# A change to a kernel

A Trainium2 kernel in raw Bass. Each change is traced through the code before it is run; then its result is given, and at the end why.

## The inputs

From the reference program:

~~~python
D_MODEL = 1024
BATCH = 1
SEQ = 1024
DEPTH = 1
N_MEM = 256
DN_HEADS = 4
DN_HEAD_DIM = 128
DN_CONV = 4
DN_CHUNK = 64
SA_HEADS = 4
SA_HEAD_DIM = 64
SA_KV_RANK = 128
IDX_HEADS = 8
IDX_DIM = 64
IDX_TOPK_MAX = 256
QBLOCK = 128
MEM_HEADS = 4
MEM_HEAD_DIM = 64
DN_WIDTH = DN_HEADS * DN_HEAD_DIM
SA_WIDTH = SA_HEADS * SA_HEAD_DIM
MEM_WIDTH = MEM_HEADS * MEM_HEAD_DIM
MIX_WIDTH = DN_WIDTH + SA_WIDTH + MEM_WIDTH
IN_SPLITS = (
    DN_WIDTH, DN_WIDTH, DN_WIDTH, DN_WIDTH, DN_HEADS, DN_HEADS,
    SA_WIDTH, SA_KV_RANK, SA_WIDTH, IDX_HEADS * IDX_DIM, IDX_DIM, IDX_HEADS,
    MEM_WIDTH, MEM_WIDTH,
)
IN_WIDTH = sum(IN_SPLITS)
DEEPNORM_ALPHA = (2.0 * DEPTH) ** 0.25
DEEPNORM_BETA = (8.0 * DEPTH) ** -0.25
LN_EPS = 1e-5
RMS_EPS = 1e-6
kernel_name = 'hybrid_deltanet_dsa_memory_deepnorm'
_drawn_inputs = setup_inputs
def setup_inputs(seed: int = 0) -> dict:
    key = jax.random.key(seed)
    ks = jax.random.split(key, 14)
    nrm = jax.random.normal
    x = nrm(ks[0], (BATCH, SEQ, D_MODEL), jnp.float32)
    mem = nrm(ks[1], (BATCH, N_MEM, D_MODEL), jnp.float32)
    w_in = nrm(ks[2], (DEPTH, D_MODEL, IN_WIDTH), jnp.float32) * D_MODEL ** -0.5
    v0 = 2 * DN_WIDTH
    w_in = w_in.at[:, :, v0:v0 + DN_WIDTH].multiply(DEEPNORM_BETA)
    conv_w = nrm(ks[3], (DEPTH, DN_CONV, 3 * DN_WIDTH), jnp.float32) * DN_CONV ** -0.5
    dn_a_log = jnp.log(jax.random.uniform(ks[4], (DEPTH, DN_HEADS), jnp.float32, 1.0, 16.0))
    dt = jnp.exp(jax.random.uniform(ks[5], (DEPTH, DN_HEADS), jnp.float32,
                                    float(np.log(1e-3)), float(np.log(1e-1))))
    dn_dt_bias = dt + jnp.log(-jnp.expm1(-dt))
    dn_norm_w = 1.0 + 0.02 * nrm(ks[6], (DEPTH, DN_HEAD_DIM), jnp.float32)
    kv_norm_w = 1.0 + 0.02 * nrm(ks[7], (DEPTH, SA_KV_RANK), jnp.float32)
    w_uk = nrm(ks[8], (DEPTH, SA_HEADS, SA_KV_RANK, SA_HEAD_DIM), jnp.float32) * SA_KV_RANK ** -0.5
    w_uv = nrm(ks[9], (DEPTH, SA_HEADS, SA_KV_RANK, SA_HEAD_DIM), jnp.float32) * (SA_KV_RANK ** -0.5 * DEEPNORM_BETA)
    w_mem_kv = nrm(ks[10], (DEPTH, D_MODEL, 2 * MEM_WIDTH), jnp.float32) * D_MODEL ** -0.5
    w_mem_kv = w_mem_kv.at[:, :, MEM_WIDTH:].multiply(DEEPNORM_BETA)
    w_out = nrm(ks[11], (DEPTH, MIX_WIDTH, D_MODEL), jnp.float32) * (MIX_WIDTH ** -0.5 * DEEPNORM_BETA)
    ln_g = 1.0 + 0.02 * nrm(ks[12], (DEPTH, D_MODEL), jnp.float32)
    ln_b = 0.02 * nrm(ks[13], (DEPTH, D_MODEL), jnp.float32)
    return {'x': x, 'mem': mem, 'w_in': w_in, 'conv_w': conv_w, 'dn_a_log': dn_a_log,
            'dn_dt_bias': dn_dt_bias, 'dn_norm_w': dn_norm_w, 'kv_norm_w': kv_norm_w,
            'w_uk': w_uk, 'w_uv': w_uv, 'w_mem_kv': w_mem_kv, 'w_out': w_out,
            'ln_g': ln_g, 'ln_b': ln_b}
def setup_inputs(seed=0):
    import zlib
    import numpy as np
    out = dict(_drawn_inputs(seed))
    spreads = {}
    factors = {'mem': 6.608,
     'dn_a_log': 2.915,
     'dn_norm_w': 59.472,
     'kv_norm_w': 26.665,
     'w_uk': 2.796,
     'w_mem_kv': 5.886,
     'ln_g': 8.359,
     'ln_b': 7.939}
    for name, (base, spread) in spreads.items():
        noise = np.random.default_rng([zlib.crc32(name.encode()), seed]).standard_normal(out[name].shape)
        drawn = base * np.exp(spread * noise) if base else spread * noise
        out[name] = __import__('jax').numpy.asarray(drawn.astype(out[name].dtype))
    for name, factor in factors.items():
        out[name] = (out[name] * factor).astype(out[name].dtype)
    return out
~~~

## The kernel

This version passes the check below. Parts that the changes do not touch are left out, as marked.

~~~python
from contextlib import ExitStack
import numpy as np
import concourse.bass as bass
from concourse import mybir
P = 128
SEQ, DM = 1024, 1024
NB = SEQ // P
KT = DM // P
NMEM = 256
DNH, DND = 4, 128
SAH, SAD, RANK = 4, 64, 128
IXH, IXD = 8, 64
TOPK = 256
DNW = DNH * DND
OFF, acc_ = {}, 0
for name_, width_ in (("qa", DNW), ("ka", DNW), ("va", DNW), ("za", DNW), ("ba", DNH), ("aa", DNH), ("qs", 256),
                      ("ckv", RANK), ("zs", 256), ("qi", IXH * IXD), ("ki", IXD), ("wi", IXH), ("qm", 256), ("zm", 256)):
    OFF[name_] = acc_
    acc_ += width_
ALPHA = 2.0 ** 0.25
LN_EPS, RMS_EPS = 1e-5, 1e-6
SLOPES = [2.0 ** (-8.0 * (i + 1) / SAH) for i in range(SAH)]
BIG = 1.0e30
TINY = 2.0 ** -126
N_SEL = NB - 2
FLOAT_BITS = 32
COUNT_GROUPS = ((7, 2), (6, 3), (5, 4))
NLEV = 7
BASE = 16
LEV0 = 4
N_MASKS = NLEV - LEV0
DIAG = P // BASE
LANES = NB * DIAG
DIAG_ROW = BASE * P + BASE
N_SIDE = 12
STAGED_MEM = ("kmT", "vm")
N_SLOTS = 3
BLOCK_ORDER = (3, 4, 2, 5, 1, 6, 0, 7)
PLACE = {b: n for n, b in enumerate(BLOCK_ORDER)}
XS_W = SAH * (SEQ + P)
MIXT_AT = 10240
# ... lines 42 to 45 left out
ALU = mybir.AluOpType
ACT = mybir.ActivationFunctionType
AX = mybir.AxisListType.X
C_ID, C_TRI, C_NEG, C_CAUS, C_ONE, C_LEV, C_KT = 0, 128, 256, 384, 512, 640, 640 + NLEV * 128
C_BIT = C_KT + SEQ
C_ALL = C_BIT + 32
def shape_constants():
# ... lines 53 to 58 left out
    c[:, C_ONE:C_ONE + P] = 1.0
    for i in range(NLEV):
        s = 1 << i
        c[:, C_LEV + i * P:C_LEV + (i + 1) * P] = (p // (2 * s) == f // (2 * s)) & (p % (2 * s) < s) & (f % (2 * s) >= s)
# ... lines 63 to 65 left out
def idx_chunks(b):
    w = (b + 1) * P
    return [(0, w)] if w <= 512 else [(0, w // 2), (w // 2, w)]
def score_at(b):
    return sum((i + 1) * P for i in range(2, b))
SCORE_W = score_at(NB)
N_SIDE_AHEAD = 16
SELECT_RATE = 0.665
def make_plan():
# ... lines 75 to 80 left out
    def select(n=1):
        for _ in range(n):
            if selection:
                for e in selection.pop(0):
                    add(e)
    add(("split", "ki"))
    for i in range(KT):
        add(("x", 0, i))
    add(("split", "qi0"))
    add(("kiT", 0))
    add(("split", "qi1"))
    add(("qiT", 0, 0))
    for i in range(KT):
        add(("x", 1, i))
    add(("qiT", 1, 0))
    add(("kiT", 1))
    add(("split", "qi2"))
    add(("qiT", 0, 1))
    add(("split", "qi3"))
    add(("qiT", 1, 1))
    add(("qiT", 2, 0))
    add(("split", "ckv"))
    add(("qiT", 2, 1))
    add(("qiT", 3, 0))
    add(("split", "k0"))
    add(("qiT", 3, 1))
    add(("ckvT", 0))
    add(("smallT",))
    add(("wis",))
    add(("ckvT", 1))
    add(("cTok", 0))
    add(("cTok", 1))
    def part_of(h, part, second=(), fourth=()):
        units = [[("proj", h, part, t, s)] for t in range(2) for s in range(4)]
        units[1] = [*second, *units[1]]
        units[3] = [*fourth, *units[3], ("conv", h, part, 0)]
        units[7] = [*units[7], ("conv", h, part, 1)]
        return units
    def head(h, after_k=(), after_q=(), between=(), after_v=()):
        late = list(after_v) or [[]]
        return [*part_of(h, 1), *after_k,
                *part_of(h, 0, [("silu", h, 1)]), *after_q,
                *between[:1], [("silu", h, 0)], *between[1:], *part_of(h, 2), *late[:1],
                [("silu", h, 2)], *late[1:]]
    side = [[("side", g, t, s)] for g in range(N_SIDE) for t in range(2) for s in range(4)]
    first_work = [*part_of(0, 1), [("kmT",)], [("gates",)], *part_of(0, 0, [("silu", 0, 1)]), [("vm",)], [("gate_sums",)]]
    n_units = len(first_work)
    index_tiles = [("idx", b, j, c) for b in range(2, NB) for c in range(len(idx_chunks(b))) for j in range(IXH)]
    for i, e in enumerate(index_tiles):
        add(e)
        if (n_units - len(first_work)) * len(index_tiles) < n_units * (i + 1):
            for u in first_work.pop(0):
                add(u)
    for unit in first_work:
        for u in unit:
            add(u)
    owed, silus = [0.0], [0]
    def woven(steps, todo):
        whole, at, n_units = sum(s for s in steps if not isinstance(s, tuple)), 0, len(todo)
        for s in steps:
            if isinstance(s, tuple):
                add(s)
                continue
            at += s
            while todo and n_units - len(todo) < n_units * at / whole:
                for e in todo.pop(0):
                    add(e)
                    silus[0] += e[0] == "silu"
                owed[0] += SELECT_RATE
            if silus[0] == 0:
                n = min(2 if s > 1.5 else 1, int(owed[0]))
                select(n)
                owed[0] -= n
            silus[0] = 0
        assert not todo
    def pair(kind, h, *rest):
        return [(kind, h, a, *rest) for a in range(2)]
    def keys_in(h):
        return [*pair("tok", h, 1), ("ksum", h)]
    def keys_scaled(h):
        return [*pair("GB", h), *pair("KB", h)]
    def product(h):
        return [*pair("U", h), ("diag_out", h)]
    ahead = [*keys_in(0), 1, ("knorm", 0), 1, *keys_scaled(0), 2, *pair("KBT", 0), 2, *product(0), 6, ("base", 0), 6, ("diag_back", 0), 2]
    woven(ahead, [[("silu", 0, 0)], *part_of(0, 2), *side[:1], [("silu", 0, 2)], *side[1:N_SIDE_AHEAD]])
    side = side[N_SIDE_AHEAD:]
    for h in range(DNH):
        more = h + 1 < DNH
        after = h + 1
        steps = [*pair("At", h), *pair("tok", h, 0), ("diag_load", h), 2, *pair("tok", h, 2), 2]
        for s in range(LEV0, NLEV):
            steps += [*pair("M", h, s), 3]
            if s == NLEV - 1 and more:
                steps += [("knorm", after)]
            steps += [*pair("XY", h, s), 3]
            if s == NLEV - 2 and more:
                steps += keys_in(after)
        steps += [*pair("nw", h), 1]
        for b in range(NB):
            if more:
                steps += {0: keys_scaled(after), 1: pair("KBT", after), 2: product(after), 4: [("base", after)], 6: [("diag_back", after)]}.get(b, [])
            steps += [("scanV", h, b), 1.2, ("scanS", h, b), 1]
        if more:
            work, side = head(after, (), (), side[:8], side[8:16]), side[16:]
        else:
            work, side = side, []
        woven(steps, work)
    add(("finals",))
    def scores(b, h):
        return [("sc", b, h, c) for c in range(len(idx_chunks(b)))]
    def attention(b):
        units = [[("pT", b, k)] for k in range(b + 1)] + [[("mpT", b, i)] for i in range(2)]
        units[0].append(("rinv", b))
        for k in range(b + 1):
            units[k + 2].append(("lat", b, k))
        return units
    def output(b):
        return [[("mixT", b, 0), ("mixT", b, 1)], [("mix_split", b)], [], [("y", b, 0)]]
    def normalise(b):
        return [("rstd", b), ("ln", b)]
    def merged(*queues):
        placed = sorted(((i + off) / (len(q) + off), qi, i) for qi, (off, q) in enumerate(queues) for i in range(len(q)))
        return [queues[qi][1][i] for _, qi, i in placed]
    first = BLOCK_ORDER[0]
    select(999)
    for e in [("cT", 0), ("cT", 1), ("deltanet_scale", first), ("qabs", first), *[t for h in range(SAH) for t in scores(first, h)], ("msc", first, 0), ("msc", first, 1)]:
        add(e)
    for n, b in enumerate(BLOCK_ORDER):
        queues = [(0, attention(b))]
        if n:
            before = output(BLOCK_ORDER[n - 1])
            before[2].append(("deltanet_scale", b))
            queues.append((1, before))
        if n > 1:
            for e in normalise(BLOCK_ORDER[n - 2]):
                add(e)
        if n + 1 < NB:
            nb = BLOCK_ORDER[n + 1]
            queues.append((0.5, [[("qabs", nb)], scores(nb, 0), *[scores(nb, h) for h in range(1, SAH)]]))
        if n < 2:
# ... lines 221 to 233 left out
    assert all(plan.index(("At", h - 1, 1)) < plan.index(("conv", h, 1, 0)) for h in range(1, DNH))
    assert all(plan.index(("silu", h, 1)) < plan.index(("tok", h, 0, 1)) for h in range(DNH))
    return with_splits(plan)
def group_of(e):
    k = e[0]
    if k == "qiT":
        return f"qi{e[1]}"
    if k == "proj":
        return f"{'qkv'[e[2]]}{e[1]}"
    if k == "side":
        return f"side{e[1]}"
    return {"kiT": "ki", "kmT": "mk", "vm": "mv", "ckvT": "ckv"}.get(k)
def group_order(plan):
    return list(dict.fromkeys(g for g in map(group_of, plan) if g))
def with_splits(plan):
    groups = group_order(plan)
    steps, seen, done = [], set(), {e[1] for e in plan if e[0] == "split"}
    for e in plan:
        g = group_of(e)
        if g and g not in seen:
            seen.add(g)
            for ahead in groups[len(seen):len(seen) + 1]:
                if ahead not in done and ahead not in ("mk", "mv"):
                    steps.append(("split", ahead))
                    done.add(ahead)
        steps.append(e)
    return steps
POOL_OF = {"kiT": "P", "qiT": "P", "ckvT": "P", "smallT": "P", "cTok": "P", "idx": "D", "gate_sums": "P",
           "kmT": "P", "vm": "P", "cT": "P", "GB": "D",
           "KBT": "L", "U": "L", "At": "D", "M": "D", "XY": "D", "nw": "D", "sc": "L",
           "msc": "D", "mixT": "D", "y": "L", "pT": "D", "lat": "P", "mpT": "D", "o": "P"}
def tiles_of(e):
    k = e[0]
    if k == "proj":
        return [("P", ("proj", *e[1:4]))] if e[4] == 0 else []
    if k == "side":
        return [("P", e[:3])] if e[3] == 0 else []
    if k == "lat":
# ... lines 272 to 281 left out
def group_columns():
    side = [OFF["qs"], OFF["qs"] + P, OFF["qm"], OFF["qm"] + P, *[OFF["za"] + i * P for i in range(4)],
            OFF["zs"], OFF["zs"] + P, OFF["zm"], OFF["zm"] + P]
    table = {"ki": [(OFF["ki"], IXD), (OFF["ba"], 2 * DNH), (OFF["wi"], IXH)], "ckv": [(OFF["ckv"], P)]}
    for i in range(4):
        table[f"qi{i}"] = [(OFF["qi"] + P * i, P)]
        for part in "qkv":
            table[f"{part}{i}"] = [(OFF[part + "a"] + P * i, P)]
    for i, at in enumerate(side):
        table[f"side{i}"] = [(at, P)]
    return table
N_KI = IXD + 2 * DNH + IXH
ROW_OF = {name: i for i, name in enumerate(group_columns())}
def build(nc, x, x_t, mem_t, w_groups, conv_t, dn_a_log, dn_dt_bias, dn_norm_w, kv_norm_w, wuk_t, w_uv, wmem_t, wout_t,
          ln_g, ln_b, consts, side_q, side_z, side_mem, diag_u, diag_x, diag_y, out, plan=None):
    plan = plan or make_plan()
    ctx = ExitStack()
    with ctx:
        def sb(name, cols):
            return ctx.enter_context(nc.sbuf_tensor(name, [P, cols], F32))
        def sem(name):
            return ctx.enter_context(nc.semaphore(name))
        cst = sb("cst", C_ALL)
        base = nc.sbuf_base
        sb("ring_and_x", N_SLOTS * 2048 + 2 * NB * KT * P)
        def over(name, start, cols, dtype=F32):
            return nc.alloc_sbuf_tensor_at(name, [P, cols], dtype, offset=base + 4 * start)
        ring = over("ring", 0, N_SLOTS * 2048)
        ring_r = over("ring_split", 0, N_SLOTS * 2048, F32R)
# ... lines 311 to 334 left out
        arena = sb("arena", 24 * 512)
# ... lines 336 to 371 left out
        def row(a, i):
            return arena[:, (12 * a + i) * 512:(12 * a + i + 1) * 512]
        def blk(ap, i):
            return ap[:, i * P:(i + 1) * P]
        def part_all(h, part):
            return q_odd if part == 0 and h % 2 else qkv[:, part, :].rearrange("p (a c) -> p a c", a=2)
        def part_block(h, part, b):
            return part_all(h, part)[:, b // 4, (b % 4) * P:(b % 4 + 1) * P]
        R_KBT, R_DEC, R_KBG, R_VB, R_U, R_ATT, R_X, R_Y = 1, 2, 3, 5, 6, 7, 8, 9
        R_UO, R_M1, R_NW, R_KB, R_QSQ = (1, 0), 2, 0, 8, 5
        R_KD = (4, 10)
        u_base, step_tmp = row(0, R_X)[0:LANES, 0:BASE * BASE], row(0, R_X)[0:LANES, BASE * BASE:BASE * BASE + BASE * BASE // 4]
        x_base, y_base = row(1, R_X)[0:LANES, 0:BASE * BASE], row(1, R_X)[0:LANES, BASE * BASE:2 * BASE * BASE]
        def both(i):
            return arena[:, :].rearrange("p (a c) -> p a c", a=2)[:, :, i * 512:(i + 1) * 512]
        def half_of(flat, a):
            blocks = flat.rearrange("(b r) -> b r", b=NB)[4 * a:4 * a + 4, 0:P * P]
            return blocks.rearrange("b (p c) -> p b c", p=P)
        def diagonal(flat):
            return flat.rearrange("(l r) -> l r", l=LANES)[:, 0:BASE * P].rearrange("l (k c) -> l k c", k=BASE)[:, :, 0:BASE]
        def av(at, n):
            return arena[:, at:at + n]
        def xs_of(b):
            at = 0 if PLACE[b] % 2 else XS_W - SAH * (b + 1) * P
            return av(at, SAH * (b + 1) * P).rearrange("p (h n) -> p h n", h=SAH)
# ... lines 397 to 421 left out
        banks = [ctx.enter_context(nc.psum_tensor(f"bank{i}", [P, 512], F32)) for i in range(8)]
# ... lines 423 to 425 left out
        for e in plan:
            for pool, key in tiles_of(e):
                n = count[pool]
                bank_of[key] = pools[pool][n % len(pools[pool])]
                use_of[key] = n // len(pools[pool]) + 1
                count[pool] += 1
        def ps(key):
            return banks[bank_of[key]]
        def vacated(key):
            return released_sem[bank_of[key]], use_of[key] - 1
        def first(key):
            return use_of[key] == 1
        def filled(key):
            return filled_sem[bank_of[key]], use_of[key]
        def released(key):
            return released_sem[bank_of[key]], use_of[key]
        def fill_of(key):
            return filled_sem[bank_of[key]]
        def release_of(key):
            return released_sem[bank_of[key]]
# ... lines 446 to 463 left out
        decays_scaled = sem("decays_scaled")
        keys_scaled = sem("keys_scaled")
        zeros_set = sem("zeros_set")
        diag_zeroed = sem("diag_zeroed")
# ... lines 468 to 490 left out
        keys_decayed = sem("keys_decayed")
# ... lines 492 to 495 left out
        for e in plan:
            seen[e[0]] = seen.get(e[0], 0) + 1
            order[e] = seen[e[0]]
        groups = group_order(plan)
# ... lines 500 to 502 left out
        for e in plan:
            if group_of(e):
                first_use.setdefault(group_of(e), e)
                last_use[group_of(e)] = e[:-1] if e[0] in ("proj", "side") else e
        opens = {first_use[g]: g for g in groups}
        load_need = {}
# ... lines 509 to 515 left out
        gates_back = [sem(f"gates_loaded{i}") for i in range(2)]
        staged = [e for e in plan if e[0] in STAGED_MEM or e[0] == "side" and e[3] == 3]
        staged_at = {e: i for i, e in enumerate(staged)}
        x_sem = [sem(f"x_loaded{i}") for i in range(2 * KT // 2)]
# ... lines 520 to 529 left out
        def raw(name):
            at, n = 2048 * (place_of[name] % N_SLOTS), 256 if name in ("mk", "mv") else P
            return ring[:, at:at + KT * n].rearrange("p (k n) -> p k n", k=KT)
        def w_lo(name):
            at = 2048 * (place_of[name] % N_SLOTS)
            return ring_r[:, at:at + 1024].rearrange("p (k n) -> p k n", k=KT)
        def w_hi(name):
            at = 2048 * (place_of[name] % N_SLOTS) + 1024
            return ring_r[:, at:at + 1024].rearrange("p (k n) -> p k n", k=KT)
        def out_piece(view, name):
            j = int(name[3:])
            return view[:, 2 * (j % 4):2 * (j % 4) + 2, 512 * (j // 4):512 * (j // 4) + 512]
        block = ctx.enter_context(nc.Block())
        @block.sync
        def _(sp):
            xv = x.rearrange("a (b p) c -> (a b) p c", p=P)
            ov = out.rearrange("a (b p) c -> (a b) p c", p=P)
            def load(i):
                g = groups[i]
                if i >= N_SLOTS:
                    sp.wait_ge(*filled(last_use[groups[i - N_SLOTS]]))
                from_ = wmem_t[g == "mv"] if g in ("mk", "mv") else w_groups[ROW_OF[g]]
                sp.dma_start(raw(g), from_).then_inc(loaded_sem[i % N_SLOTS], 16)
            def load_x(h, i):
                cs = slice(2 * i, 2 * i + 2)
                sp.dma_start(x_raw[:, h, cs, :], x_t[:, h, cs, :]).then_inc(x_sem[h * KT // 2 + i], 16)
# ... lines 556 to 575 left out
            for e in plan:
                i = place_of.get(opens.get(e), 0)
                if i and i + 2 < len(groups):
                    load(i + 2)
                if e in staged_at:
                    key = e[:3] if e[0] == "side" else e
                    sp.wait_ge(*released(key))
                    if e[0] == "side":
                        to = side_q[e[1]] if e[1] < 4 else side_z[e[1] - 4]
                        sp.dma_start(to[:, e[2] * 512:(e[2] + 1) * 512], stage[:, :]).then_inc(side_stored, 16)
                    else:
                        sp.dma_start(side_mem[STAGED_MEM.index(e[0])], stage[:, :]).then_inc(side_stored, 16)
                if e[0] == "diag_out":
# ... lines 589 to 596 left out
                    sp.dma_start(u_base.rearrange("l (k j) -> l k j", k=BASE), diagonal(diag_u)).then_inc(u_diag_loaded, 16)
                if e[0] == "diag_back":
                    h = e[1]
                    if h == 0:
# ... lines 601 to 621 left out
            def load_queries(n):
                cols = slice(BLOCK_ORDER[n] * P, (BLOCK_ORDER[n] + 1) * P)
                sp.dma_start(qsTv[:, n % 2], side_q[0:2, :, cols].rearrange("m p t -> p m t")).then_inc(queries_back[n % 2], 16)
                sp.dma_start(qmTv[:, n % 2], side_q[2:4, :, cols].rearrange("m p t -> p m t")).then_inc(queries_back[n % 2], 16)
            def load_gates(n):
                cols = slice(BLOCK_ORDER[n] * P, (BLOCK_ORDER[n] + 1) * P)
                sp.dma_start(zgT[:, n % 2], side_z[:, :, cols].rearrange("c p t -> p c t")).then_inc(gates_back[n % 2], 16)
# ... lines 629 to 660 left out
        def _(pe):
            def group(dst, pairs):
                for i, (w, r) in enumerate(pairs):
                    last = nc.tensor.matmul(dst, w, r, start=(i == 0), stop=(i == len(pairs) - 1))
                return last
            def project(dst, name, t, chunks):
                for c in chunks:
                    hi, lo = w_hi(name)[:, c, :], w_lo(name)[:, c, :]
                    xh, xl = x_hi[:, t, c, :], x_lo[:, t, c, :]
                    nc.tensor.matmul(dst, hi, xh, start=(c == 0), stop=False)
                    nc.tensor.matmul(dst, hi, xl, start=False, stop=False)
                    last = nc.tensor.matmul(dst, lo, xh, start=False, stop=(c == KT - 1))
                return last
            def tp(dst, src, n=P):
                return nc.tensor.transpose(dst, src, ident[0:n, 0:n])
            for e in plan:
                k = e[0]
                if k in ("kiT", "qiT", "ckvT"):
# ... lines 679 to 683 left out
                    for c in range(KT):
                        if k == "kiT" or k == "qiT" and t == 1:
                            pe.wait_ge(x_split, order["x", t, c])
                        last = project(ps(e)[:, :], group_of(e), t, (c,))
# ... lines 688 to 771 left out
                elif k == "tok":
# ... lines 773 to 779 left out
                    last.then_inc(fill_of(e), 1)
                elif k == "KBT":
                    h, a = e[1:]
                    pe.wait_ge(*released(("tok", h, a, 1)))
# ... lines 784 to 798 left out
                elif k in ("U", "At"):
                    h, a = e[1:]
                    pe.wait_ge(*released(("KBT", h, a)))
                    if not first(e):
                        pe.wait_ge(*vacated(e))
# ... lines 804 to 807 left out
                elif k == "M":
# ... lines 809 to 813 left out
                    else:
                        pe.wait_ge(*released(("XY", h, a, s - 1)))
                    if not first(e):
                        pe.wait_ge(*vacated(e))
                    for i in range(4):
                        last = nc.tensor.matmul(ps(e)[:, i * P:(i + 1) * P], blk(row(a, R_UO[s % 2]), i), blk(row(a, R_X), i), start=True, stop=True)
                    last.then_inc(fill_of(e), 1)
                elif k == "XY":
                    h, a, s = e[1:]
                    pe.wait_ge(*released(("M", h, a, s)))
# ... lines 824 to 828 left out
                    for i in range(4):
                        m1 = blk(row(a, R_M1), i)
                        if s < NLEV - 1:
                            last = nc.tensor.matmul(ps(e)[:, i * 64:(i + 1) * 64], blk(row(a, R_Y), i),
                                                    m1.rearrange("p (n t) -> p n t", t=2 * w)[:, :, 0:w], start=True, stop=True)
                        last = nc.tensor.matmul(ps(e)[:, 256 + i * 64:256 + (i + 1) * 64], m1,
                                                blk(row(a, R_Y), i).rearrange("p (n t) -> p n t", t=2 * w)[:, :, w:2 * w], start=True, stop=True)
                    last.then_inc(fill_of(e), 1)
                elif k == "nw":
                    h, a = e[1:]
                    pe.wait_ge(*released(("XY", h, a, NLEV - 1)))
                    pe.wait_ge(keys_decayed, 2 * h + a + 1)
                    if not first(e):
# ... lines 842 to 845 left out
                elif k == "scanV":
# ... lines 847 to 849 left out
                    if i == 0:
                        pe.wait_ge(*released(("nw", h, a)))
                    if not first(key):
                        pe.wait_ge(*vacated(key))
# ... lines 854 to 972 left out
        def _(dve):
            v = nc.vector
            dve_chain = ctx.enter_context(nc.semaphore("dve_chain"))
            steps = [0]
            def link(ins):
                steps[0] += 1
                ins.then_inc(dve_chain, 1)
                dve.wait_ge(dve_chain, steps[0])
            def bc(ap, n):
                return ap.unsqueeze(2).broadcast_to([P, ap.shape[1], n])
            def rep(ap, n):
                return ap.unsqueeze(1).broadcast_to([P, n, ap.shape[1]])
            def quad(ap):
                return ap.rearrange("p (b t) -> p b t", b=4)
            def scaled_by_decay(e, h, a, to):
                dve.wait_ge(*filled(e))
                dve.wait_ge(decays_scaled, 2 * h + a + 1)
                v.tensor_tensor(row(a, to), ps(e)[:, :], row(a, R_DEC), ALU.mult).then_inc(release_of(e), 1)
            def add_outputs(h, b):
                key = ("O", h, b)
                o_ = oall[:, b, h, :]
                if b == 0:
                    dve.wait_ge(*filled(key))
                    last = v.tensor_copy(o_, ps(key)[:, P:2 * P])
                else:
                    dve.wait_ge(state_outputs_ready, h * (NB - 1) + b)
                    last = v.tensor_tensor(o_, o_, ps(key)[:, P:2 * P], ALU.add)
                last.then_inc(release_of(key), 1)
# ... lines 1001 to 1007 left out
            for e in plan:
# ... lines 1009 to 1036 left out
                elif k == "qiT":
# ... lines 1038 to 1042 left out
                    last.then_inc(release_of(e), 1)
                elif k == "side" and e[1] < 4 and e[3] == 3:
                    key = e[:3]
                    dve.wait_ge(*filled(key))
# ... lines 1047 to 1129 left out
                elif k == "gate_sums":
# ... lines 1131 to 1135 left out
                    v.tensor_tensor(s_dG, s_Gt, s_G, ALU.subtract).then_inc(gate_steps_by_dve, 1)
                elif k == "cT" and e[1] == 1:
                    dve.wait_ge(*filled(e))
                    v.tensor_copy(cT[:, 512:1024], ps(e)[:, :]).then_inc(release_of(e), 1)
                elif k == "conv":
                    h, part, t = e[1:]
                    dve.wait_ge(*released(("proj", h, part, t)))
                    if (h, part, t) == (0, 1, 0):
                        dve.wait_ge(cw_sem, 16)
                    if t == 0 and part == 0 and h > 1:
                        dve.wait_ge(*filled(("O", h - 2, NB - 1)))
                    if t == 0 and part and h:
                        dve.wait_ge(*filled(("At", h - 1, 1) if part == 1 else ("tok", h - 1, 1, 2)))
                    y = part_all(h, part)[:, t, :]
# ... lines 1150 to 1163 left out
                elif k == "KB":
# ... lines 1165 to 1171 left out
                    qs_ = slice(4 * a, 4 * a + 4)
                    v.tensor_tensor(quad(row(a, R_KB)), quad(ps(key)[:, :]), bc(f_kb[:, qs_], P), ALU.mult).then_inc(keys_scaled, 1)
                    v.tensor_tensor(quad(row(a, R_KD[h % 2])), quad(ps(key)[:, :]), bc(f_kd[:, qs_], P), ALU.mult).then_inc(release_of(key), 1)
                elif k == "At":
                    h, a = e[1:]
                    scaled_by_decay(e, h, a, R_ATT)
                elif k == "tok" and e[3] == 2:
                    h, a, part = e[1:]
                    if a == 0:
                        for c in range(2):
                            dve.wait_ge(*released(("tok", h, c, 0)))
                            v.tensor_reduce(s_ssq[:, h * NB + 4 * c:h * NB + 4 * c + 4], quad(row(c, R_QSQ)), AX, ALU.add).then_inc(q_squares_summed, 1)
                    dve.wait_ge(q_squares_summed, 2 * h + a + 1)
                    dve.wait_ge(*filled(e))
                    cols = slice(h * NB + 4 * a, h * NB + 4 * a + 4)
                    v.tensor_tensor(quad(row(a, R_VB)), quad(ps(e)[:, :]), bc(s_beta[:, cols], P), ALU.mult).then_inc(release_of(e), 1)
                elif k == "GB":
                    h, a = e[1:]
                    dve.wait_ge(*filled(e))
                    v.tensor_tensor(quad(row(a, R_DEC)), quad(ps(e)[:, :]), rep(cst[:, C_NEG:C_NEG + P], 4), ALU.add).then_inc(release_of(e), 1)
                elif k == "U":
                    h, a = e[1:]
                    scaled_by_decay(e, h, a, R_U)
                elif k == "XY":
                    h, a, s = e[1:]
                    w = 1 << s
                    dve.wait_ge(*filled(e))
                    halves = "p (n t) -> p n t"
                    if s < NLEV - 1:
                        xh = row(a, R_X).rearrange(halves, t=2 * w)[:, :, 0:w]
                        v.tensor_tensor(xh, xh, ps(e)[:, 0:256].rearrange(halves, t=w), ALU.subtract)
                    yh = row(a, R_Y).rearrange(halves, t=2 * w)[:, :, w:2 * w]
                    v.tensor_tensor(yh, yh, ps(e)[:, 256:512].rearrange(halves, t=w), ALU.subtract).then_inc(release_of(e), 1)
                elif k == "scanV":
                    h, b = e[1:]
                    key = ("V", h, b)
                    dve.wait_ge(*filled(key))
                    v.tensor_copy(vnew[:, (b % 2) * P:(b % 2 + 1) * P], ps(key)[:, 0:P]).then_inc(release_of(key), 1)
                    if b:
                        add_outputs(h, b - 1)
                elif k == "scanS":
                    h, b = e[1:]
                    if b < NB - 1:
                        key = ("S", h, b)
                        dve.wait_ge(*filled(key))
                        new = dn_s[:, ((b + 1) % 2) * P:((b + 1) % 2 + 1) * P]
                        if b == 0:
                            last = v.tensor_copy(new, ps(key)[:, 0:P])
                        else:
                            last = v.scalar_tensor_tensor(new, dn_s[:, (b % 2) * P:(b % 2 + 1) * P], s_gl[:, h * NB + b:h * NB + b + 1],
                                                          ps(key)[:, 0:P], ALU.mult, ALU.add)
                        last.then_inc(release_of(key), 1)
                    if b == NB - 1:
                        add_outputs(h, b)
                elif k == "finals":
                    dve.wait_ge(kt_sem, 16)
                    v.tensor_tensor(dm01[:, 0:P], cst[:, C_KT + 7 * P:C_KT + 8 * P], cst[:, C_CAUS:C_CAUS + P], ALU.add)
                    v.tensor_copy(dm01[:, P:2 * P], cst[:, C_KT + 6 * P:C_KT + 7 * P])
                    link(v.tensor_tensor(dm01[:, 2 * P:3 * P], cst[:, C_KT + 7 * P:C_KT + 8 * P], cst[:, C_CAUS:C_CAUS + P], ALU.add))
                elif k == "dm":
                    b, stage_ = e[1:]
                    w = (b + 1) * P
                    one = slice(b - 2, b - 1)
                    d = score[:, score_at(b):score_at(b + 1)]
                    above, ties, rank = picked_above[:, 0:w], picked_ties[:, 0:w], tie_rank[:, 0:w]
                    if stage_ == 0:
                        link(v.tensor_scalar(above, d, candidate[:, one], 0.0, ALU.is_gt, ALU.add, accum_out=n_low[:, one]))
                    elif stage_ == 1:
                        link(v.tensor_scalar(ties, d, candidate[:, one], None, ALU.is_equal))
                    elif stage_ == 2:
                        v.tensor_scalar(n_off[:, one], n_low[:, one], -1.0, TOPK + 0.5, ALU.mult, ALU.add)
                        link(v.tensor_tensor_scan(rank, ties, ties, 0.0, ALU.add, ALU.max))
                    elif stage_ == 3:
                        link(v.scalar_tensor_tensor(ties, rank, n_off[:, one], ties, ALU.is_le, ALU.mult))
                    elif stage_ == 4:
                        link(v.scalar_tensor_tensor(ties, above, -1.0, ties, ALU.add, ALU.add))
                    else:
                        dve.wait_ge(kt_sem, 16)
                        kt0 = C_KT + (7 - b) * P
                        v.scalar_tensor_tensor(d, ties, BIG, cst[:, kt0:kt0 + w], ALU.mult, ALU.add).then_inc(keys_selected, 1)
                elif k == "sc":
                    b, h, c = e[1:]
                    lo, hi = idx_chunks(b)[c]
                    d = dm01[:, b * P:(2 * b + 1) * P] if b < 2 else score[:, score_at(b):score_at(b + 1)]
                    if (b, h, c) == (BLOCK_ORDER[0], 0, 0):
                        dve.wait_ge(keys_selected, N_SEL)
                    dve.wait_ge(*filled(e))
                    v.tensor_tensor_reduce(xs_of(b)[:, h, lo:hi], d[:, lo:hi], ps(e)[:, 0:hi - lo], 1.0, -3.0e38, ALU.add, ALU.max,
                                                   mxp[:, 2 * h + c:2 * h + c + 1]).then_inc(release_of(e), 1)
# ... lines 1261 to 1265 left out
                elif k == "msc":
# ... lines 1267 to 1269 left out
                    v.tensor_scalar(mmx[:, 2 * i:2 * i + 2], mmx[:, 2 * i:2 * i + 2], -0.125, None, ALU.mult).then_inc(mem_max_ready, 1)
                elif k == "pT" and e[2] % 2:
                    dve.wait_ge(*filled(e))
                    v.tensor_copy(pTb[(order[e] - 1) % 3], ps(e)[:, :]).then_inc(release_of(e), 1)
                elif k == "mpT" and e[2] == 1:
                    dve.wait_ge(*filled(e))
                    v.tensor_copy(mpT[1], ps(e)[:, :]).then_inc(release_of(e), 1)
# ... lines 1277 to 1325 left out
        def _(act):
            sc = nc.scalar
            act_chain = ctx.enter_context(nc.semaphore("act_chain"))
            steps = [0]
            def link(ins):
                steps[0] += 1
                ins.then_inc(act_chain, 1)
                act.wait_ge(act_chain, steps[0])
            def copy(dst, src, scale=1.0):
                return sc.activation(dst, src, ACT.Copy, scale=scale)
            def square_output(h, b):
                act.wait_ge(*released(("O", h, b)))
                if h or b:
                    act.wait_ge(output_squares_ready, h * NB + b)
                sc.activation(junk[:, :], oall[:, b, h, :], ACT.Square,
                              accum_out=s_oss[:, b * 4 + h:b * 4 + h + 1]).then_inc(output_squares_ready, 1)
            silu_loaded = [False]
            def exp_ln_table():
                if silu_loaded[0]:
                    sc.preload_act_table_set("natural_log_exp_and_others")
                    silu_loaded[0] = False
            sc.preload_act_table_set("natural_log_exp_and_others")
            act.wait_ge(small_constants_set, 1)
            for e in plan:
                k = e[0]
                if k in ("silu", "side"):
                    silu_loaded[0] = silu_loaded[0] or k == "silu" or e[1] >= 4 and e[3] == 3
                elif k in ("gates", "knorm", "GB", "finals"):
                    exp_ln_table()
# ... lines 1355 to 1374 left out
                elif k == "qiT":
# ... lines 1376 to 1379 left out
                    last.then_inc(query_hi_ready, 1)
                elif k == "side" and e[1] >= 4 and e[3] == 3:
                    key = e[:3]
                    act.wait_ge(*filled(key))
# ... lines 1384 to 1419 left out
                elif k == "gate_sums":
# ... lines 1421 to 1423 left out
                    sc.activation(s_gl, s_Gt, ACT.Exp).then_inc(gate_steps_by_act, 1)
                elif k == "cT" and e[1] == 0:
                    act.wait_ge(*filled(e))
                    copy(cT[:, 0:512], ps(e)[:, :]).then_inc(release_of(e), 1)
                elif k == "proj" and e[4] == 3:
                    h, part, t = e[1:4]
                    key = ("proj", h, part, t)
                    n = h * 3 + (1, 0, 2).index(part)
                    act.wait_ge(*filled(key))
                    if n and t == 0:
                        act.wait_ge(conv_done, 2 * n)
                    copy(hbuf[:, 3 + t * 512:3 + (t + 1) * 512], ps(key)[:, :]).then_inc(release_of(key), 1)
                elif k == "silu":
                    h, part = e[1:]
                    n = h * 3 + (1, 0, 2).index(part)
                    act.wait_ge(conv_done, 2 * n + 2)
                    sc.activation(part_all(h, part), part_all(h, part), ACT.Silu).then_inc(silu_done, 1)
                elif k == "tok" and e[3] == 1:
                    h, a = e[1:3]
                    if h == 0:
                        act.wait_ge(diag_zeroed, 64)
                    act.wait_ge(*filled(e))
                    sc.activation(row(a, R_KD[h % 2]), ps(e)[:, :], ACT.Square).then_inc(k_squares_ready, 1)
                elif k == "tok" and e[3] == 0:
                    h, a = e[1:3]
                    act.wait_ge(*filled(e))
# ... lines 1450 to 1455 left out
                elif k == "GB":
# ... lines 1457 to 1462 left out
                    last.then_inc(decays_ready, 1)
                elif k == "KBT":
                    h, a = e[1:]
                    act.wait_ge(*filled(e))
                    copy(row(a, R_KBT), ps(e)[:, :]).then_inc(release_of(e), 1)
                elif k == "M":
                    h, a, s = e[1:]
                    act.wait_ge(*filled(e))
                    copy(row(a, R_M1), ps(e)[:, :]).then_inc(release_of(e), 1)
                elif k == "nw":
                    h, a = e[1:]
                    act.wait_ge(*filled(e))
                    copy(row(a, R_NW), ps(e)[:, :], -1.0).then_inc(release_of(e), 1)
                elif k == "scanS":
                    h, b = e[1:]
                    if b:
                        act.wait_ge(*filled(("O", h, b)))
                        copy(oall[:, b, h, :], ps(("O", h, b))[:, 0:P], s_eG[:, h * NB + b:h * NB + b + 1]).then_inc(state_outputs_ready, 1)
                    if h or b:
                        square_output(*((h, b - 1) if b else (h - 1, NB - 1)))
                elif k == "finals":
# ... lines 1484 to 1504 left out
                elif k == "msc":
# ... lines 1506 to 1511 left out
                    last.then_inc(release_of(e), 1)
                elif k == "pT" and e[2] % 2 == 0:
                    act.wait_ge(*filled(e))
                    copy(pTb[(order[e] - 1) % 3], ps(e)[:, :]).then_inc(release_of(e), 1)
                elif k == "lat" and e[2] == e[1]:
                    key = ("lat", e[1])
                    act.wait_ge(*filled(key))
                    copy(latT, ps(key)[:, :]).then_inc(release_of(key), 1)
                elif k == "mpT" and e[2] == 0:
                    act.wait_ge(*filled(e))
                    copy(mpT[0], ps(e)[:, :]).then_inc(release_of(e), 1)
                elif k == "mixT" and e[2] == 1:
                    b = e[1]
                    act.wait_ge(*released(("mixT", b, 0)))
# ... lines 1526 to 1530 left out
                    link(sc.activation(rstd, mv[:, 1:2], ACT.Ln, bias=eps_ln))
                    sc.activation(rstd, rstd, ACT.Exp, scale=-0.5).then_inc(ln_rstd_ready, 1)
        @block.gpsimd
        def _(pool):
            g = nc.gpsimd
            pool_chain = ctx.enter_context(nc.semaphore("pool_chain"))
            steps = [0]
            def link(ins):
                steps[0] += 1
                ins.then_inc(pool_chain, 1)
                pool.wait_ge(pool_chain, steps[0])
            def rep(ap, n):
                return ap.unsqueeze(1).broadcast_to([P, n, ap.shape[1]])
            def quad(ap):
                return ap.rearrange("p (b t) -> p b t", b=4)
            def bc(ap, n):
                return ap.unsqueeze(2).broadcast_to([P, ap.shape[1], n])
            def refine(root, x, scratch):
                link(g.tensor_tensor(scratch, root, root, ALU.mult))
                link(g.tensor_tensor(scratch, scratch, x, ALU.mult))
                link(g.tensor_scalar(scratch, scratch, -0.5, 1.5, ALU.mult, ALU.add))
                return g.tensor_tensor(root, root, scratch, ALU.mult)
            def mask_level(h, a, s):
                g.tensor_tensor(quad(row(a, R_UO[s % 2])), quad(row(a, R_U)), rep(cst[:, C_LEV + s * P:C_LEV + (s + 1) * P], 4),
                                ALU.mult).then_inc(level_masked, 1)
            g.memset(both(R_KD[0]), 0.0).then_inc(zeros_set, 1)
            pool.wait_ge(c_sem, 16)
            for e in plan:
                k = e[0]
                if k == "KB":
                    h, a = e[1:]
                    cols = slice(h * NB + 4 * a, h * NB + 4 * a + 4)
                    pool.wait_ge(decays_ready, 2 * h + a + 1)
                    pool.wait_ge(inverse_norms_ready, h + 1)
                    g.tensor_tensor(quad(row(a, R_DEC)), quad(row(a, R_DEC)), bc(rs_k[:, 4 * a:4 * a + 4], P), ALU.mult).then_inc(decays_scaled, 1)
                    pool.wait_ge(keys_scaled, 2 * h + a + 1)
                    g.tensor_tensor(quad(row(a, R_KBG)), quad(row(a, R_KB)), bc(s_eG[:, cols], P), ALU.mult).then_inc(keys_decayed, 1)
                elif k == "U":
                    h, a = e[1:]
                    pool.wait_ge(*released(e))
                    mask_level(h, a, LEV0)
                elif k == "At":
                    h, a = e[1:]
                    if h:
                        pool.wait_ge(*filled(("V", h - 1, NB - 1)))
                    mask_level(h, a, LEV0 + 1)
                elif k == "M" and e[3] == LEV0 + 1:
                    h, a = e[1:3]
                    pool.wait_ge(*filled(("M", h, a, LEV0)))
                    mask_level(h, a, LEV0 + 2)
                elif k == "base":
                    h = e[1]
                    grid = "p (k j) -> p k j"
                    u3, x3, y3 = (t.rearrange(grid, j=BASE) for t in (u_base, x_base, y_base))
                    pool.wait_ge(keys_decayed, 2 * h + 2)
                    link(g.memset(x_base, 0.0))
                    link(g.memset(x_base[:, 0:BASE * BASE:BASE + 1], 1.0))
                    pool.wait_ge(u_diag_loaded, 16 * (h + 1))
                    for i in range(BASE - 1):
                        m, n = BASE - 1 - i, i + 1
                        part = step_tmp[:, 0:m * n].rearrange("p (r c) -> p r c", c=n)
                        link(g.tensor_tensor(part, u3[:, i, n:BASE].unsqueeze(2).broadcast_to([LANES, m, n]),
                                             x3[:, i, 0:n].unsqueeze(1).broadcast_to([LANES, m, n]), ALU.mult))
                        link(g.tensor_tensor(x3[:, n:BASE, 0:n], x3[:, n:BASE, 0:n], part, ALU.subtract))
                    g.tensor_copy(y3, x3.rearrange("p k j -> p j k")).then_inc(base_inverted, 1)
                elif k == "finals":
                    pool.wait_ge(query_norms_ready, 1)
                    link(g.tensor_tensor(s_tmp, s_f, s_f, ALU.mult))
                    pool.wait_ge(output_squares_ready, DNH * NB)
                    link(g.tensor_tensor(s_y, s_oss, s_tmp, ALU.mult))
                    g.tensor_scalar(s_y, s_y, 1.0 / (DND * DND), RMS_EPS, ALU.mult, ALU.add).then_inc(output_squares_scaled, 1)
                    pool.wait_ge(output_norms_ready, 1)
                    link(refine(s_orn, s_y, s_tmp))
                    link(g.tensor_scalar(s_orn, s_orn, DND ** -0.5, None, ALU.mult))
                    link(g.tensor_tensor(s_orn, s_orn, s_f, ALU.mult))
                elif k == "rstd":
                    b = e[1]
                    pool.wait_ge(ln_rstd_ready, PLACE[b] + 1)
                    link(g.tensor_scalar(s_y[:, 0:1], mv[:, 1:2], LN_EPS, None, ALU.add))
                    refine(rstd, s_y[:, 0:1], s_tmp[:, 0:1]).then_inc(ln_rstd_refined, 1)
                elif k == "deltanet_scale":
                    b = e[1]
                    if PLACE[b]:
                        pool.wait_ge(*filled(("mixT", BLOCK_ORDER[PLACE[b] - 1], 0)))
                    m = mix[:, 0:512].rearrange("p (h d) -> p h d", h=4)
                    g.tensor_tensor(m, oall[:, b, :, :], s_orn[:, 4 * b:4 * b + 4].unsqueeze(2).broadcast_to([P, 4, P]), ALU.mult).then_inc(deltanet_scaled, 1)
                elif k == "ln" and e[1] != BLOCK_ORDER[-1]:
                    b = e[1]
                    pool.wait_ge(ln_scaled, PLACE[b] + 1)
                    if PLACE[b] == 0:
                        pool.wait_ge(ln_sem, 32)
                    link(g.tensor_tensor(yres, yres, lng, ALU.mult))
                    g.tensor_tensor(yres, yres, lnb, ALU.add).then_inc(row_finished, 1)
def kernel(**inputs):
# ... lines 1625 to 1628 left out
    def by_chunks(a):
        return a.reshape(KT, P, -1).transpose(1, 0, 2)
# ... lines 1631 to 1651 left out
    for name, a in laid.items():
        a = _np.ascontiguousarray(a)
        arrays[f"in_{name}"] = a
        args.append(nc.dram_tensor(f"in_{name}", a.shape, _mybir.dt.from_np(a.dtype), kind="ExternalInput").ap())
    for name, shape in (("side_q", (4, P, SEQ)), ("side_z", (KT, P, SEQ)), ("side_mem", (2, P, 2 * NMEM)),
                        *((f"diag_{n}", (LANES * DIAG_ROW,)) for n in "uxy")):
        args.append(nc.dram_tensor(name, shape, _mybir.dt.float32, kind="Internal").ap())
    args.append(nc.dram_tensor("out_y", (1, SEQ, DM), _mybir.dt.float32, kind="ExternalOutput").ap())
# ... lines 1660 to 1663 left out
~~~

## The check

Each version is built for the chip and then run in the instruction-level simulator with its race detector on. The run must end, and the outputs must be finite and agree with the reference within bounds. A version can fail by a data race, a semaphore race, a deadlock, NaN or inf, wrong values, a read of memory that it has not written, or a refusal by the build. The simulator fills memory that was never written with NaN and refuses most reads of bytes that still belong to an earlier tile.

## Change 1, to the kernel above

~~~diff
--- before.py
+++ after.py
@@ -116,12 +116,8 @@
         units[3] = [*fourth, *units[3], ("conv", h, part, 0)]
         units[7] = [*units[7], ("conv", h, part, 1)]
         return units
-    def head(h, after_k=(), after_q=(), between=(), after_v=()):
-        late = list(after_v) or [[]]
-        return [*part_of(h, 1), *after_k,
-                *part_of(h, 0, [("silu", h, 1)]), *after_q,
-                *between[:1], [("silu", h, 0)], *between[1:], *part_of(h, 2), *late[:1],
-                [("silu", h, 2)], *late[1:]]
+    def head(h, rest):
+        return [*part_of(h, 1), *part_of(h, 0, [("silu", h, 1)]), [("silu", h, 0)], *part_of(h, 2), *rest[:1], [("silu", h, 2)], *rest[1:]]
     side = [[("side", g, t, s)] for g in range(N_SIDE) for t in range(2) for s in range(4)]
     first_work = [*part_of(0, 1), [("kmT",)], [("gates",)], *part_of(0, 0, [("silu", 0, 1)]), [("vm",)], [("gate_sums",)]]
     n_units = len(first_work)
@@ -172,16 +168,19 @@
             steps += [*pair("M", h, s), 3]
             if s == NLEV - 1 and more:
                 steps += [("knorm", after)]
-            steps += [*pair("XY", h, s), 3]
+            steps += pair("XY", h, s)
+            if s == NLEV - 1 and more:
+                steps += keys_scaled(after)
+            steps += [3]
             if s == NLEV - 2 and more:
                 steps += keys_in(after)
         steps += [*pair("nw", h), 1]
         for b in range(NB):
             if more:
-                steps += {0: keys_scaled(after), 1: pair("KBT", after), 2: product(after), 4: [("base", after)], 6: [("diag_back", after)]}.get(b, [])
+                steps += {1: pair("KBT", after), 2: product(after), 4: [("base", after)], 6: [("diag_back", after)]}.get(b, [])
             steps += [("scanV", h, b), 1.2, ("scanS", h, b), 1]
         if more:
-            work, side = head(after, (), (), side[:8], side[8:16]), side[16:]
+            work, side = head(after, side[:16]), side[16:]
         else:
             work, side = side, []
         woven(steps, work)
@@ -1207,8 +1206,6 @@
                     key = ("V", h, b)
                     dve.wait_ge(*filled(key))
                     v.tensor_copy(vnew[:, (b % 2) * P:(b % 2 + 1) * P], ps(key)[:, 0:P]).then_inc(release_of(key), 1)
-                    if b:
-                        add_outputs(h, b - 1)
                 elif k == "scanS":
                     h, b = e[1:]
                     if b < NB - 1:
@@ -1221,6 +1218,8 @@
                             last = v.scalar_tensor_tensor(new, dn_s[:, (b % 2) * P:(b % 2 + 1) * P], s_gl[:, h * NB + b:h * NB + b + 1],
                                                           ps(key)[:, 0:P], ALU.mult, ALU.add)
                         last.then_inc(release_of(key), 1)
+                    if b:
+                        add_outputs(h, b - 1)
                     if b == NB - 1:
                         add_outputs(h, b)
                 elif k == "finals":
~~~

### Trace

1. Hunks in order.
 - `head` is simplified: the 16 side units that sat partly between the q and v projections now follow v, with one before `("silu", h, 2)`.
 - `keys_scaled(after)`, meaning `GB` x2 and `KB` x2 of head h+1, moves from scan block 0 to directly after `XY` of level NLEV-1, ahead of `nw` of head h. It touches arena rows `R_DEC`=2, `R_KBG`=3, `R_KB`=8, `R_KD`=4/10, one D-pool tile per `GB`, and the semaphores `decays_ready`, `decays_scaled`, `keys_scaled`, `keys_decayed`.
 - The `{0: ...}` entry goes, and the `head` call becomes `head(after, side[:16])`.
 - On DVE, `add_outputs(h, b - 1)` moves from `scanV` to `scanS`, after the state update. It touches `oall`, the O banks and `state_outputs_ready`.

2. `head` counts. Before: 8 k units, 8 q, 1+1+7 (side, silu, side), 8 v, 1+1+7 (side, silu, side) = 42. After: 8+8+1+8+1+1+15 = 42. Side starts with 96 units, 16 go to `ahead`, leaving 80; three heads take 48 and 32 remain for head 3. Nothing is lost or doubled.

3. Is the silu of k early enough for `keys_in(after)`? The weights of `steps` for one head are 2+2, then 6 per level for levels 4, 5, 6 (18), then 1, then 8 x 2.2 = 17.6, in all 40.6. `keys_in` follows weight 16: 42 x 16/40.6 = 16.55, so 17 units are placed. `("silu", h, 1)` is in unit 9. Its fraction is unchanged, so this closes.

4. Is the v part overwritten sooner than its reader allows? `("conv", h, 2, 0)` is now in unit 17+3 = 20. DVE still waits `filled(("tok", h - 1, 1, 2))`, which is placed at weight 2. The `At` wait covers the k part. Closed by those two waits.

5. PE order for h=0 at the last level, before: M(0,a,6), XY(0,a,6), work, nw(0,0), nw(0,1), one weight of work, GB(1,0), GB(1,1). After: M, XY(0,0,6), XY(0,1,6), GB(1,0), GB(1,1), work of weight 3, nw(0,0), nw(0,1). The added window runs from weight 22 to 25, or 23 to 26 units. Three units (indices 23, 24, 25) lie in it: the last two v projections and one side unit.

6. Does `GB` of head 1 destroy row 2 while it is still `R_M1`? DVE writes `row(a, R_DEC)` after `dve.wait_ge(*filled(e))`. That fill is issued on PE after both XY(0,a,6). The Trainium skill's TensorE page states that matmuls start and complete in program order, so M1 has been read by then. ACT's copy into M1 preceded XY. Closed.

7. Does `KB` of head 1 destroy X (row 8) too soon? At s = 6 the branch `if s < NLEV - 1` is false for X, so XY reads only `R_Y` and `R_M1`; the last printed reader of X is M(0,a,6). On DVE, GB(1,a) has waited for a fill behind that M. With the finished inverse in Y, row 8 is free, provided that `nw` uses Y; its operand line is left out. Row 4/10 alternates by `h % 2`, so head 1's KD goes to row 10 while head 0 scans with row 4.

8. Row 3, `R_KBG`, has a single place for every head. GpSimd writes it in `KB`: `g.tensor_tensor(quad(row(a, R_KBG)), quad(row(a, R_KB)), ...)` `.then_inc(keys_decayed, 1)`. `nw` waits `pe.wait_ge(keys_decayed, 2 * h + a + 1)`: the decayed keys are what it consumes. The operand line itself (842 to 845) is left out, but that wait names exactly this row's producer. Question: what holds GpSimd's write for head 1 behind PE's read in nw(0,a)?

9. GpSimd's waits in `KB` of (1,0) are all printed.
 - `decays_ready` 3: ACT in `GB`, behind DVE's masked decays and GB(1,0).
 - `inverse_norms_ready` 2: knorm of head 1, placed before XY(0,a,6).
 - `keys_scaled` 3: DVE's write of `R_KB` in KB(1,0).

 None of these names nw. In the passing plan GB(1,0) followed nw(0,1) on PE, so `filled(GB)` implied that both nw groups had completed, and DVE and GpSimd inherited that. The new plan puts GB first, so `filled(GB)` now implies only XY(0,1,6).

10. Could another printed wait restore the order? nw(0,0) waits `released(XY(0,0,6))` and `keys_decayed` ≥ 1, met since head 0. It has no dependence from GpSimd's new write. GpSimd's earlier `At` wait, `filled(("V", h - 1, NB - 1))`, belongs to a later plan position for head 1. The M branch waits only for `("M", h, a, LEV0)`. DVE does nothing at `nw`, and ACT's copy to `R_NW` feeds the scan, not `KB`. Lines 1165 to 1171 of DVE's `KB` are left out and are not guessed at; no printed line closes the pair.

11. Value consequence on a likely schedule: PE has the projection matmuls of three units in front of nw(0,0), while DVE, ACT and GpSimd handle GB/KB(1,0) in parallel. Row 3 can receive head 1's keys before nw(0,0) reads head 0's. The count also rises to 3, which a `>= 1` wait cannot distinguish. The same occurs for heads 1 to 2 and 2 to 3; at h=3 `more` is false.

12. D pool: GB takes its bank before nw. The GB release is by DVE in `GB` and is not behind nw in any printed line, so no cycle shows.

13. `add_outputs` move. At b=0 nothing moves. At b=1, DVE now waits V(1), copies vnew, waits S(1), updates state, then releases O(h,0). At b=7 there is no S tile; it does add_outputs 6 and then 7. ACT's `square_output(h, b-1)` comes after its `state_outputs_ready` increment for b, while add_outputs(b-1) needs only `h*7 + b-1`, so these two do not form a cycle. A PE cycle would need PE to wait for O(b-1)'s bank before it fills S(b); the pool mapping is left out, so this stays possible only. vnew's slot is reused at b+2, behind `filled(V)` in PE order.

14. Weighed: the side reordering, row 2, row 8 and the output move show no failure in printed lines. Row 3 lost the implicit nw-before-GB order. GpSimd's write of `R_KBG` for head h+1 and PE's nw read for head h are then unordered on every schedule, so the race detector should report this before any value comparison. The forecast is a data race on `R_KBG`, the remaining doubt being the unseen DVE lines of `KB`.

Verdict before the run: it fails with a data race (chance of passing: 17 in 100).

### Result

The version failed with a data race.

~~~text
RaceCondition: Single-core race (core 0)
WRITE(arena) without proper synchronization with prior op READ(arena) which is PE instruction #1007, but this WRITE is only synchronized with PE instructions through #988.
Prior Instruction I-1624 :  PE Matmult wait:S[released6]>=25 out=[dt.float32@bank6_set:[[512, 128], [1, 128]]] in=[dt.float32@arena_set+4608:[[12288, 128], [1, 128]], dt.float32@arena_set+1536:[[12288, 128], [1, 128]]] start_tensor_calc=True stop_tensor_calc=True tile_size=(128, 128) tile_position=(0, 0) 
Current Instruction I-8537 :  PL TensorTensor wait:S[keys_scaled]>=3 out=[dt.float32@arena_set+1536:[[12288, 128], [1, 512]]] in=[dt.float32@arena_set+4096:[[12288, 128], [1, 512]], dt.float32@sc32_set+264:[[512, 128], [1, 4], [0, 128]]] op=AluOpType.mult  update:S[keys_decayed]++1
~~~

## Trying a fix

Step 9 found it: the GpSimd write at 1536 (row 3, `R_KBG`), after `keys_scaled` 3, is ordered only through PE #988, while #1007 in `nw` of head 0 still reads that row. `KB` needs its own wait on `nw`, which keeps the early `keys_scaled(after)`.

~~~diff
--- before.py
+++ after.py
@@ -1563,4 +1563,6 @@
                     pool.wait_ge(inverse_norms_ready, h + 1)
                     g.tensor_tensor(quad(row(a, R_DEC)), quad(row(a, R_DEC)), bc(rs_k[:, 4 * a:4 * a + 4], P), ALU.mult).then_inc(decays_scaled, 1)
+                    if h:
+                        pool.wait_ge(*filled(("nw", h - 1, a)))
                     pool.wait_ge(keys_scaled, 2 * h + a + 1)
                     g.tensor_tensor(quad(row(a, R_KBG)), quad(row(a, R_KB)), bc(s_eG[:, cols], P), ALU.mult).then_inc(keys_decayed, 1)
~~~

The fill of `nw` for the same head and half comes after its four reads of row 3, and each half has its own row, so all three head changes are covered. The new wait comes after `decays_scaled` is raised, and no printed line ahead of `nw` on PE needs head 1's `keys_decayed`, so no cycle shows. What remains is a fault hidden behind this one, chiefly in the left-out `KB` lines or the O banks after the moved `add_outputs`. Chance of passing: 84 in 100.

The patched version passed the check.

The run confirms that GpSimd's wait on `nw` cures the race and that no deadlock follows (the patched version was not run on a chip). It does not test the `head` or `add_outputs` hunk alone. Each `R_KBG` write for a next head now follows `nw`; the other early work of `keys_scaled(after)` stays. The forecast's "four reads", and that the fill of `nw` follows them, rest on the left-out `nw` lines, as the message shows one matmul.

## Why change 1 failed

The rule comes from the message and the code's waits: a row with one place for every head may be rewritten only when the write is ordered behind its last reader; between two engines that takes a wait, direct or inherited. Before the change, `GB` of the next head stood after both `nw` on PE. DVE's `filled(GB)` wait covered the reads, and GpSimd inherited that order. The Trainium skill's architecture page calls unsynchronised access to the same memory a real hazard. A chip could let head 1's keys replace head 0's before `nw` reads them (not run).

The trace in hindsight. The forecast was right. Steps 8 to 10 decided it.

Step 5 is false in "from weight 22 to 25, or 23 to 26 units" and "indices 23, 24, 25": the moved keys stand at weight 19 and the window ends at 22, so 20 to 23 units, indices 20, 21, 22. "the last two v projections and one side unit" is false too: all three are v projections.

Step 7 left open whether `nw` uses Y; offset 4608 in the message is row 9, `R_Y`, and settles it for the matmul shown. The possible bank cycle of step 13 and the D-pool order of step 12 did not deadlock in the patched version, which passed. Steps 7, 8, 10 and 13 rested partly on left-out lines.

To carry over. When work for the next head moves ahead of a consumer of this head, list every buffer that the moved work writes and that an earlier head may still read. For each, find what orders the write behind the last read, including an order inherited only through plan order on another engine, here PE.
